# A change to a kernel

A Trainium2 kernel in raw Bass. Each change is traced through the code before it is run; then its result is given, and at the end why.

## The inputs

From the reference program:

~~~python
D_MODEL = 1024
BATCH = 1
SEQ = 256
DEPTH = 1
N_HEADS = 8
N_KV_HEADS = 2
HEAD_DIM = 64
WINDOW = 128
BLOCK = 128
ATTN_Q = N_HEADS * HEAD_DIM
ATTN_KV = N_KV_HEADS * HEAD_DIM
N_BUCKETS = 32
MAX_EXACT = N_BUCKETS // 2
MAX_DISTANCE = 128
GM_WIDTH = 512
GM_GROUPS = 4
GM_GROUP_DIM = GM_WIDTH // GM_GROUPS
GM_CHUNK = 128
IN_WIDTH = ATTN_Q + 2 * ATTN_KV + 2 * GM_WIDTH + 2 * D_MODEL
N_GROUPS = 4
EXPERTS_PER_GROUP = 8
N_EXPERTS = N_GROUPS * EXPERTS_PER_GROUP
TOP_K = 2
D_EXPERT = 512
MOE_BLOCK = 128
EPS = 1e-6
NEG = -1e30
DEPTH_2 = 2
CHUNK = 64
CONV_CH = 512
CONV_WIDTH = 3
GLA_HEADS = 4
GLA_DK = 64
GLA_DV = 128
GLA_KW = GLA_HEADS * GLA_DK
GLA_VW = GLA_HEADS * GLA_DV
GATE_RANK = 16
GATE_NORMALIZER = 16.0
GATE_LOG_MIN = -1.0
MIX_WIDTH = CONV_CH + GLA_VW
IN_WIDTH_2 = 3 * CONV_CH + 2 * GLA_KW + 2 * GLA_VW + GATE_RANK
D_FF = 2816
N_EXPERTS_2 = 8
D_FF_EXPERT = 2816
N_DENSE = (DEPTH_2 + 1) // 2
N_MOE = DEPTH_2 // 2
LN_EPS = 1e-5
RMS_EPS = 1e-6
def setup_inputs(seed=0):
    out = dict(first_inputs(seed))
    for name, value in second_inputs(seed + 1).items():
        if name != "x":
            out[name + "_2"] = value
    return out
def setup_inputs(seed=0):
    import zlib
    import numpy as np
    out = dict(_drawn_inputs(seed))
    spreads = {}
    factors = {'sinks': 4.456,
     'gm_ln_g': 3.038,
     'gm_ln_b': 2.764,
     'b_router_g': 8.0,
     'b_router_e': 3.885,
     'gk_b_2': 7.548,
     'gla_norm_w_2': 5.591}
    for name, (base, spread) in spreads.items():
        noise = np.random.default_rng([zlib.crc32(name.encode()), seed]).standard_normal(out[name].shape)
        drawn = base * np.exp(spread * noise) if base else spread * noise
        out[name] = jnp.asarray(drawn.astype(out[name].dtype))
    for name, factor in factors.items():
        out[name] = (out[name] * factor).astype(out[name].dtype)
    return out
~~~

## The kernel

This version passes the check below. Parts that the changes do not touch are left out, as marked.

~~~python
from contextlib import ExitStack
import math
import numpy as np
import concourse.bass as bass
from concourse import mybir
F32 = mybir.dt.float32
I32 = mybir.dt.int32
ALU = mybir.AluOpType
ACT = mybir.ActivationFunctionType
AX = mybir.AxisListType.X
P = 128
D = 1024
KD = D // P
T = 256
TT = T // P
# ... lines 16 to 19 left out
HEADS, HD, GROUP_HEADS = 8, 64, 4
# ... lines 21 to 24 left out
RMS_EPS = 1e-6
LN_EPS = 1e-5
# ... lines 27 to 34 left out
AW = 6 * D * 2 // (NE1 // 2)
# ... lines 36 to 40 left out
SH1, SC1, G1, SH2, SC2, G2 = range(6)
# ... lines 42 to 51 left out
        self.sem, self.n = sem, 0
# ... lines 53 to 69 left out
def build(nc, a, out):
    with ExitStack() as ctx:
        def sb(name, shape, dt=F32):
            return ctx.enter_context(nc.sbuf_tensor(name, shape, dt))
        def sem(name):
            return ctx.enter_context(nc.semaphore(name))
        ring = sb("ring", [P, SLOTS, SLOT])
        x = sb("x", [P, TT, D])
        hT = sb("hT", [P, KD, T])
# ... lines 79 to 81 left out
        rowB = sb("rowB", [P, 2, D])
        arena = sb("arena", [P, 13824])
        ident = sb("ident", [P, P])
        triu = sb("triu", [P, P])
        chunk_triu = sb("chunk_triu", [P, P])
        chunk_tril = sb("chunk_tril", [P, P])
        colA = sb("colA", [P, 104])
        colB = sb("colB", [P, 96])
# ... lines 90 to 95 stand in the diff
        poscol = sb("poscol", [P, TT], I32)
        relD = sb("relD", [P, BUCKETS * HEADS])
        starts = sb("starts", [P, BUCKETS + 1])
        sinkB = sb("sinkB", [P, HEADS])
# ... lines 100 to 105 stand in the diff
        chosen_by = sb("chosen_by", [P, TT, NE1])
        fits = sb("fits", [P, 2], I32)
        iota = sb("iota", [P, SL])
        ones = sb("ones", [P, P])
        strict = sb("strict", [P, P])
        gkw2 = sb("gkw2", [16, T])
# ... lines 112 to 121 left out
        bias = view(0, HEADS, 384)
# ... lines 123 to 128 left out
        gv = view(7680, TT, 512)
# ... lines 130 to 174 left out
        ps = ctx.enter_context(nc.psum_tensor("ps", [P, 8, CH], F32))
        ring_full = [sem(f"ring_full{i}") for i in range(SLOTS)]
        ring_free = sem("ring_free")
        v_full, v_free, a_full, a_free = sem("v_full"), sem("v_free"), sem("a_full"), sem("a_free")
        PH = [{n: sem(f"{n}_{ph}") for n in ("gate_full", "up_full", "silu_done", "hid_ready", "y_free", "unit_full",
                                             "side_full", "side_free", "pick_ready")}
              for ph in ("moe1", "ffn", "moe2")]
        ada_full, ada_step, row_copied, mod_full = (
# ... lines 183 to 189 stand in the diff
        dist_ready, bias_pool, pool_step = sem("dist_ready"), sem("bias_pool"), sem("pool_step")
        act_step = sem("act_step")
# ... lines 192 to 198 stand in the diff
            sem(s) for s in ("silu_c", "gelu_u", "gelu_v", "sig_ab", "exps_done", "sink_exp", "gk_e", "gk_l",
                             "gla_exp", "silu_gate", "router_exp"))
# ... lines 201 to 210 left out
            return ring[:, s, 2 * KD * FU:3 * KD * FU].rearrange("p (k n) -> p k n", k=2)
        MOE1_SEQ = 12 + 7 + 5
# ... lines 213 to 220 stand in the diff
            r = Ring()
            def load(parts):
                s, _, free = r.take(len(parts))
                if free is not None:
                    sp.wait_ge(ring_free, free)
                at = 0
                for src in parts:
                    kt, n = src.shape[1], src.shape[2]
                    sp.dma_start(ring[:, s, at:at + kt * n].rearrange("p (k n) -> p k n", k=kt), src)\
                      .then_inc(ring_full[s], 16)
                    at += kt * n
# ... lines 232 to 249 left out
            def load_experts(gate, up, down, ne, body_e, units, ada=None):
                body = body_e * units
                at = r.loop(ne // body_e, body)
                with sp.Fori(0, ne // body_e) as i:
                    for j in range(body):
                        if ada is not None and j == 1:
                            sp.wait_ge(ada_step, i * KD + 1)
                            rounds = 6 * D // AW
                            src = ada[bass.ds(i // rounds, 1), :, bass.ds((i % rounds) * AW, AW)]
# ... lines 259 to 301 left out
        def _(pool):
# ... lines 303 to 351 left out
            for b in range(BUCKETS):
# ... lines 353 to 358 left out
                for i, h in enumerate(POOL_HEADS):
                    ins = pool.tensor_tensor(bias[:, h, :], bias[:, h, :], pool_add[i], ALU.add)
# ... lines 361 to 367 left out
            for layer in range(2):
                for one, two in ((a["ln1_g_2"][layer], a["ln1_b_2"][layer]),
                                 (a["ln2_g_2"][layer], a["ln2_b_2"][layer])):
                    pool.wait_ge(H["rows_used"], used)
                    for i, v in enumerate((one, two)):
                        pool.dma_start(rowB[:, i, :], v.partition_broadcast(P)).then_inc(got_rows, 16)
                    used += 1
        @block.scalar
        def _(act):
            def load(dst, src, s):
                act.dma_start(dst, src, allow_slow_non_contiguous=True).then_inc(s, 16)
# ... lines 379 to 385 left out
            load(posrow, a["positions"][0].partition_broadcast(P), got_pos)
            load(poscol[:, :], a["positions"][0].rearrange("(t p) -> p t", p=P), got_pos)
            load(relB, a["rel_bias"].rearrange("b h -> (b h)").partition_broadcast(P), got_pos)
            load(sinkB[:, :], a["sinks"][0].partition_broadcast(P), got_pos)
            ws = prob[:, 0, :].rearrange("p (g s) -> p g s", g=4)
            load(ws, a["gm_w_s"][0].rearrange("g t s -> t g s"), got_spatial)
# ... lines 392 to 397 stand in the diff
            load(b_router[:, 0:4], a["b_router_g"][0].partition_broadcast(P), got_router)
            load(b_router[:, 4:36], a["b_router_e"][0].partition_broadcast(P), got_router)
            def load_layer(layer):
                load(gkw2[:, :], a["gk_w2_2"][layer], got_layer)
                load(gkbB[:, :], a["gk_b_2"][layer].partition_broadcast(P), got_layer)
                load(glnB[:, :], a["gla_norm_w_2"][layer].partition_broadcast(P), got_layer)
            load_layer(0)
            na = [0]
            def group():
                act.wait_ge(a_full, na[0] + 1)
                na[0] += 1
                return 4 + (na[0] - 1) % 4
# ... lines 410 to 419 stand in the diff
                               ACT.Gelu_apprx_tanh).then_inc(a_free, 1)
            for t in range(TT):
                bank = group()
                act.activation(gv[:, t, :], ps[:, bank, :], ACT.Gelu_apprx_tanh).then_inc(a_free, 1)
            for g in range(4):
                bank = group()
                act.activation(gaT[:, 2 * g:2 * g + 2, :], ps[:, bank, :].rearrange("p (a b) -> p a b", a=2),
                               ACT.Sigmoid).then_inc(a_free, 1)
            for g in range(4):
                bank = group()
                act.activation(gbT[:, 2 * g:2 * g + 2, :], ps[:, bank, :].rearrange("p (a b) -> p a b", a=2),
                               ACT.Sigmoid).then_inc(a_free, 1)
            for g in range(6):
# ... lines 433 to 435 left out
                for i in range(nh):
                    w = CH // nh
                    ins = act.activation(prob[:, g, i * w:(i + 1) * w], prob[:, g, i * w:(i + 1) * w], ACT.Exp,
                                         bias=stat[:, 16 + st + i:17 + st + i], accum_out=stat[:, 32 + st + i:33 + st + i])
                ins.then_inc(exps_done, 1)
            act.wait_ge(H["sink_ready"], 1)
            act.activation(stat[:, 64:80], stat[:, 48:64], ACT.Exp).then_inc(sink_exp, 1)
            def experts(layer, q, n, body, cap):
                act.wait_ge(H["fits_ready"], layer + 1)
# ... lines 445 to 461 left out
            def tokens():
                for t in range(TT):
                    for half in range(2):
# ... lines 465 to 470 stand in the diff
            act.activation(rt[:, 144:160], rt[:, 128:144], ACT.Exp).then_inc(router_exp, 1)
# ... lines 472 to 477 stand in the diff
                act.wait_ge(H["gk_abs"], layer + 1)
# ... lines 479 to 481 left out
                bank = group()
                act.activation(ebT, ps[:, bank, :].rearrange("p (a b) -> p a b", a=2), ACT.Exp).then_inc(act_step, 1)
                act.wait_ge(act_step, layer + 1)
                act.activation(enbT, ps[:, bank, :].rearrange("p (a b) -> p a b", a=2), ACT.Exp, scale=-1.0)\
                   .then_inc(a_free, 1)
                bank = group()
                act.activation(er, ps[:, bank, :].rearrange("p (a b) -> p a b", a=2), ACT.Exp).then_inc(a_free, 1)
                na[0] += 4
# ... lines 490 to 495 stand in the diff
                        if j >= 2:
                            act.wait_ge(PH[1]["hid_ready"], j - 1)
# ... lines 498 to 503 stand in the diff
                    act.wait_ge(H["mix_ready"], 3)
                    experts(1, PH[2], NE2 // 4, 4 * U2, CAP2)
        @block.vector
        def _(dve):
            nv, nf = [0], [0]
            def step(ins, name="dve_step", wait=True):
                c = S[name]
                c.n += 1
                ins.then_inc(c.sem, 1)
                if wait:
                    dve.wait_ge(c.sem, c.n)
                return ins
            def group():
                nf[0] += 1
                dve.wait_ge(v_full, nf[0])
                nv[0] += 1
                return (nv[0] - 1) % 4
            def freed(ins):
                ins.then_inc(v_free, 1)
            def freed_wait(ins):
                ins.then_inc(v_free, 1)
                dve.wait_ge(v_free, nv[0])
# ... lines 526 to 566 left out
            def relative_bias(lo, hi):
                base = S["dve_step"].n
                def mask(bk, m):
                    dve.tensor_scalar(m, dist, starts[:, bass.ds(bk, 1)], None, ALU.is_ge).then_inc(H["dve_step"], 1)
                dve.tensor_scalar(mask_v, dist, starts[:, 4 * lo:4 * lo + 1], None, ALU.is_ge).then_inc(H["dve_step"], 1)
                base += 1
                with dve.Fori(0, hi - lo) as r_:
                    for i in range(4):
# ... lines 575 to 578 left out
                        for hd in range(6):
                            ins = dve.scalar_tensor_tensor(
                                out=bias[:, hd, :], in0=m, scalar=relD[:, bass.ds(bk * HEADS + hd, 1)],
                                in1=bias[:, hd, :], op0=ALU.mult, op1=ALU.add)
                        ins.then_inc(H["dve_step"], 1)
                S["dve_step"].n = base + 8 * (hi - lo)
                dve.wait_ge(H["dve_step"], S["dve_step"].n)
            rows_got = 0
# ... lines 587 to 597 left out
            def rms(dst):
                for t in range(TT):
                    step(dve.tensor_tensor_reduce(out=tok[:, t, :], in0=x[:, t, :], in1=x[:, t, :], scale=1.0,
                                                  scalar=0.0, op0=ALU.mult, op1=ALU.add, accum_out=stat[:, 80 + t:81 + t]))
                rstd(stat[:, 82:84], stat[:, 80:82], 1.0 / D, RMS_EPS)
                for t in range(TT):
                    ins = dve.tensor_scalar(dst[:, t, :], x[:, t, :], stat[:, 82 + t:83 + t], None, ALU.mult)
# ... lines 605 to 617 stand in the diff
                return modT[:, m, s * KD:(s + 1) * KD]
            dve.wait_ge(bias_started, 1)
            dve.wait_ge(consts_ready, 1)
            relative_bias(0, EARLY)
            dve.wait_ge(got_x, 16)
# ... lines 623 to 630 stand in the diff
                b = group()
                freed(dve.tensor_copy(qT[:, 2 * g:2 * g + 2, :], bank2(b)))
            b = group()
            freed(dve.tensor_copy(kT, ps[:, b, 0:T]))
            b = group()
# ... lines 636 to 642 stand in the diff
                        at = 84 + 12 * t + 6 * i
                        ins = dve.bn_stats(stat[:, at:at + 6], v[:, t, i * 512:(i + 1) * 512])
                step(ins)
                for t in range(TT):
                    ins = dve.bn_aggr(stat[:, 108 + 2 * t:110 + 2 * t], stat[:, 84 + 12 * t:84 + 12 * t + 6 * m]
                                      .rearrange("p (a b) -> p a b", b=6))
                step(ins)
                step(dve.tensor_copy(stat[:, 80:82], stat[:, 108:112].rearrange("p (a b) -> p a b", b=2)[:, :, 1]))
                rstd(stat[:, 82:84], stat[:, 80:82], 1.0, eps)
# ... lines 652 to 664 stand in the diff
            dve.wait_ge(got_spatial, 32)
            for t in range(TT):
                b = group()
                step(dve.tensor_tensor(tok[:, t, 0:512].rearrange("p (a b) -> p a b", a=4), bank4(b), bsB[:, :, :], ALU.add))
                freed(dve.tensor_tensor(guT[:, :, t * P:(t + 1) * P], guT[:, :, t * P:(t + 1) * P],
# ... lines 670 to 673 left out
            for g in range(6):
# ... lines 675 to 681 left out
                freed_wait(dve.scalar_tensor_tensor(out=pg, in0=ps[:, b, :].rearrange("p (a b) -> p a b", a=nh),
# ... lines 683 to 686 left out
                     "scores_ready")
            for blk in range(2):
# ... lines 689 to 695 stand in the diff
            dve.wait_ge(sink_exp, 1)
            step(dve.tensor_tensor(stat[:, 32:48], stat[:, 32:48], stat[:, 64:80], ALU.add))
# ... lines 698 to 704 left out
            for g in range(6):
                b = group()
                freed_wait(dve.tensor_copy(pT[:, g, :], ps[:, b, :]))
# ... lines 708 to 713 left out
            for g in range(4):
                b = group()
                freed_wait(dve.tensor_tensor(gaT[:, 2 * g:2 * g + 2, :], gaT[:, 2 * g:2 * g + 2, :], bank2(b), ALU.mult))
                ins = dve.tensor_tensor(gaT[:, 2 * g:2 * g + 2, :], gaT[:, 2 * g:2 * g + 2, :],
                                        gbT[:, 2 * g:2 * g + 2, :], ALU.add)
                step(ins, "merged_ready")
            def gated_sum(g, keep, cuts, a_groups=None):
                for i, (c0, c1) in enumerate(cuts):
                    for t in range(TT):
                        if a_groups is not None and i < 2:
                            n = a_groups + 2 * i + t
                            dve.wait_ge(a_full, n + 1)
                            step(dve.tensor_tensor(tok[:, t, c0:c1], ps[:, 4 + n % 4, 0:c1 - c0], gB[:, g, c0:c1],
                                                   ALU.mult))
                            dve.scalar_tensor_tensor(out=x[:, t, c0:c1], in0=x[:, t, c0:c1], scalar=keep,
                                                     in1=tok[:, t, c0:c1], op0=ALU.mult, op1=ALU.add)\
                               .then_inc(a_free, 1)
                            dve.wait_ge(a_free, n + 1)
                            continue
                        b = group()
                        freed_wait(dve.tensor_tensor(tok[:, t, c0:c1], ps[:, b, 0:c1 - c0], gB[:, g, c0:c1], ALU.mult))
                        step(dve.scalar_tensor_tensor(out=x[:, t, c0:c1], in0=x[:, t, c0:c1], scalar=keep,
                                                      in1=tok[:, t, c0:c1], op0=ALU.mult, op1=ALU.add))
# ... lines 737 to 743 stand in the diff
                step(dve.tensor_tensor(dst, src, val.unsqueeze(2).to_broadcast([P, g, n]), ALU.is_equal))
                step(dve.tensor_tensor(dst, dst, rev[:, 8 - n:8].unsqueeze(1).to_broadcast([P, g, n]), ALU.mult))
# ... lines 746 to 752 left out
            freed_wait(dve.tensor_tensor(logits, ps[:, b, 0:72].rearrange("p (a b) -> p a b", a=2),
# ... lines 754 to 816 left out
            def ada_sums(i):
                dve.wait_ge(ada_full, i * 16 + 16)
                for k in range(KD):
                    if k == 0:
                        ins = dve.tensor_scalar(ada_part, ada_w[:, 0, :], csT[:, 1, 0:1], None, ALU.mult)
                    else:
                        ins = dve.scalar_tensor_tensor(out=ada_part, in0=ada_w[:, k, :], scalar=csT[:, 1, k:k + 1],
# ... lines 824 to 830 left out
            def unit(q, u, j, e, last, weight, seq, first):
# ... lines 832 to 837 left out
                if last:
                    dve.wait_ge(ring_free, seq + 1)
                    for t in range(TT):
                        for half in range(2):
# ... lines 842 to 844 left out
                            else:
                                ins = dve.scalar_tensor_tensor(out=dst, in0=ps[:, 2 * t + half, :], scalar=weight(t),
# ... lines 847 to 860 left out
            def experts_slots(q, n, body_e, units, seq, cap, epg, with_ada):
# ... lines 862 to 884 left out
                def combined(i, k):
                    for c in range(4):
                        t, half = c // 2, c % 2
# ... lines 888 to 936 left out
                                                  op0=ALU.mult, op1=ALU.add))
# ... lines 938 to 953 stand in the diff
                for g in range(2):
                    b = group()
                    freed_wait(dve.tensor_copy(ccT[:, 2 * g:2 * g + 2, :], bank2(b)))
                step(dve.memset(zT[:, :, 0:2], 0.0))
                for g in range(2):
                    b = group()
                    freed_wait(dve.tensor_tensor(zT[:, 2 * g:2 * g + 2, 2:T + 2], ccT[:, 2 * g:2 * g + 2, :], bank2(b), ALU.mult))
                for dst in (q2T, k2T, k_tok):
                    b = group()
                    freed_wait(dve.tensor_copy(dst, bank2(b)))
                for t in range(TT):
                    b = group()
                    freed_wait(dve.tensor_copy(v2[:, t, :], ps[:, b, :]))
                b = group()
                freed_wait(dve.tensor_copy(glT, ps[0:16, b, 0:T]))
                step(dve.memset(stat[:, 124:125], 0.0), "glow_ready", wait=False)
                b = group()
                dve.wait_ge(got_layer, 48 * (layer + 1))
                freed_wait(dve.tensor_tensor(gk, bank2(b), gkbB[:, :].unsqueeze(1).to_broadcast([P, 2, T]), ALU.add))
# ... lines 973 to 979 left out
                for tap in range(3):
                    for c in range(4):
                        w = colA[:, 80 + layer * 12 + tap * 4 + c:81 + layer * 12 + tap * 4 + c]
                        src = zT[:, c, tap:tap + T]
                        if tap == 0:
                            ins = dve.tensor_scalar(conv[:, c, :], src, w, None, ALU.mult)
                        else:
                            ins = dve.scalar_tensor_tensor(out=conv[:, c, :], in0=src, scalar=w, in1=conv[:, c, :],
# ... lines 988 to 1002 left out
                for c in range(3):
# ... lines 1004 to 1006 left out
                    else:
                        for f in range(2):
                            ins = dve.scalar_tensor_tensor(out=state[:, c, f, :], in0=state[:, c - 1, f, :],
                                                           scalar=ebT[:, f, c * CK + CK - 1:c * CK + CK],
                                                           in1=ps[:, b, f * DV:(f + 1) * DV], op0=ALU.mult, op1=ALU.add)
                        freed_wait(ins)
                step(dve.memset(stat[:, 126:127], 0.0), "states_ready", wait=False)
                for par in range(2):
                    b = group()
                    freed_wait(dve.tensor_copy(
# ... lines 1017 to 1024 left out
                for t in range(TT):
                    step(dve.tensor_tensor(o8[:, GH * t:GH * t + GH, :], o8[:, GH * t:GH * t + GH, :],
                                           stat[:, 8 + GH * t:8 + GH * t + GH].unsqueeze(2).to_broadcast([P, GH, DV]),
                                           ALU.mult), "o_normed", wait=False)
                step(dve.memset(stat[:, 121:122], 0.0), "layer_used")
                for t in range(TT):
                    b = group()
# ... lines 1032 to 1048 stand in the diff
                    b = group()
                    freed_wait(dve.tensor_copy(r2(0, 8), ps[:, b, 0:16].rearrange("p (a b) -> p a b", a=2)))
                    m1, m2 = rt[:, 310:312], rt[:, 312:314]
                    top2(r2(0, 8), r2(160, 8), r2(176, 8), r2(192, 8), m1, m2, sc2)
                    step(dve.tensor_tensor(rt[:, 16:18], m2, m1, ALU.subtract), wait=False)
# ... lines 1054 to 1061 left out
                    step(dve.tensor_tensor(combine[:, :, 0:8], r2(160, 8), r2(176, 8), ALU.add))
                    slots(1, NE2, CAP2, EPG2)
# ... lines 1064 to 1073 stand in the diff
            r = Ring()
            nv, na = [0], [0]
# ... lines 1076 to 1093 left out
            def gv_():
                if nv[0] >= 4:
                    pe.wait_ge(v_free, nv[0] - 3)
                nv[0] += 1
                return (nv[0] - 1) % 4
            def ga_():
                if na[0] >= 4:
                    pe.wait_ge(a_free, na[0] - 3)
                na[0] += 1
                return 4 + (na[0] - 1) % 4
            def take(dmas=1):
                s, full, _ = r.take(dmas)
                pe.wait_ge(ring_full[s], full)
                return s
            def transposes(src, n, rows_, bank, rid=P):
                for j in range(n):
                    last = tr(ps[0:P, bank, j * rows_:(j + 1) * rows_], src(j), ident[0:rid, 0:rid])
                return last
# ... lines 1112 to 1139 left out
            def gates(m):
                for g in range(2):
                    pe.wait_ge(H["gate_cols"], 2 * m + g + 1)
                    for half in range(2):
                        bank = gv_()
                        for j in range(4):
                            last = mm(ps[:, bank, j * P:(j + 1) * P], colsB[:, 4 * half + j, :], ident[:, :],
                                      start=True, stop=True)
# ... lines 1148 to 1156 stand in the diff
                        last = mm(ps[0:m, bank, i * T:(i + 1) * T], w[:, k, cols(f):cols(f) + m], rhs(k),
                                         start=(k == 0), stop=(k == kt - 1))
# ... lines 1159 to 1164 left out
            def h_rhs(k):
                return hT[:, k, :]
            def h_lhs(k, t):
# ... lines 1168 to 1176 stand in the diff
            for g in range(2):
                feature_major(w, h_rhs, (2 * g, 2 * g + 1), gv_()).then_inc(v_full, 1)
            feature_major(w, h_rhs, (4,), gv_()).then_inc(v_full, 1)
            bank = gv_()
            token_major(h_lhs, w, 0, 640, 768, bank)
            token_major(h_lhs, w, 1, 640, 768, bank, at=P).then_inc(v_full, 1)
            free()
            pe.wait_ge(H["mod_read"], 1)
            s = take()
            for g in range(2):
                feature_major(slot(s, KD, CH), h_rhs, (2 * g, 2 * g + 1), ga_()).then_inc(a_full, 1)
            free()
            s = take()
            for t in range(TT):
                token_major(h_lhs, slot(s, KD, CH), t, 0, CH, ga_()).then_inc(a_full, 1)
            free()
            for c in range(4):
                s = take()
                for g in range(2):
                    feature_major(slot(s, KD, CH), h_rhs, (2 * g, 2 * g + 1), ga_()).then_inc(a_full, 1)
# ... lines 1197 to 1224 left out
            for blk in range(2):
# ... lines 1226 to 1238 left out
                last.then_inc(v_full, 1)
            pe.wait_ge(H["ya_ready"], 1)
            for c in range(2):
                s = take()
                for g in range(2):
                    feature_major(slot(s, 4, CH), lambda k: yaT[:, k, :], (2 * g, 2 * g + 1), gv_(), kt=4)\
                        .then_inc(v_full, 1)
                free()
            pe.wait_ge(H["merged_ready"], 4)
            for c in range(2):
                s = take()
                for t in range(TT):
                    token_major(lambda k, t: gaT[:, k, t * P:(t + 1) * P], slot(s, KD, CH), t, 0, CH, gv_())\
                        .then_inc(v_full, 1)
# ... lines 1253 to 1259 stand in the diff
                for t in range(TT):
                    last = token_major(h_lhs, w, t, 0, n, bank, at=t * n)
                last.then_inc(v_full, 1)
            router(w_router, 36)
            def unit_in(q, s, u, full, j, first):
                pe.wait_ge(ring_full[s], full)
# ... lines 1266 to 1284 left out
            def experts_all(q, at, n, body_e, units, with_ada):
                body = body_e * units
                with pe.Fori(0, n) as i:
# ... lines 1288 to 1290 left out
                    for j in range(body):
                        s, full, _ = at(i, j)
# ... lines 1293 to 1302 left out
            def experts_slots(q, at, n, body_e, units, cap, epg, with_ada):
# ... lines 1304 to 1318 left out
                def combine_(i, k, done, first=False):
                    pe.wait_ge(q["y_free"], done)
                    for c in range(4):
                        t, half = c // 2, c % 2
# ... lines 1323 to 1376 left out
            def experts(layer, q, n, body_e, units, cap, epg, with_ada):
# ... lines 1378 to 1380 left out
                pe.wait_ge(a_free, na[0])
# ... lines 1382 to 1386 left out
            def find_slots(layer, ne):
                for t in range(TT):
                    for half in range(2):
# ... lines 1390 to 1392 left out
                        last.then_inc(a_full, 1)
                pe.wait_ge(H["chosen_ready"], layer + 1)
# ... lines 1395 to 1399 left out
                last.then_inc(v_full, 1)
            find_slots(0, NE1)
# ... lines 1402 to 1411 stand in the diff
                    for g in range(2):
                        feature_major(slot(s, KD, CH), h_rhs, (2 * g, 2 * g + 1), gv_()).then_inc(v_full, 1)
# ... lines 1414 to 1416 left out
                for g in range(2):
                    feature_major(w, h_rhs, (2 * g, 2 * g + 1), gv_()).then_inc(v_full, 1)
                bank = gv_()
                token_major(h_lhs, w, 0, T, 2 * T, bank)
                token_major(h_lhs, w, 1, T, 2 * T, bank, at=T).then_inc(v_full, 1)
                free()
                s = take()
                for t in range(TT):
                    token_major(h_lhs, slot(s, KD, CH), t, 0, CH, gv_()).then_inc(v_full, 1)
# ... lines 1426 to 1428 left out
                for t in range(TT):
                    token_major(h_lhs, w, t, 0, CH, ga_()).then_inc(a_full, 1)
                feature_major(w, h_rhs, (0,), gv_(), cols=lambda f: CH, m=16).then_inc(v_full, 1)
                free()
                pe.wait_ge(H["glow_ready"], layer + 1)
                pe.wait_ge(got_layer, 48 * (layer + 1))
# ... lines 1435 to 1496 left out
                for t in range(TT):
                    pe.wait_ge(H["o_normed"], 2 * layer + t + 1)
                    transposes(lambda j: o_tok[:, t, j * P:(j + 1) * P], 4, P, gv_()).then_inc(v_full, 1)
                pe.wait_ge(H["ya_ready"], 2 + layer)
                for s, t, n, bank in projected:
# ... lines 1502 to 1504 left out
                    last.then_inc(a_full, 1)
                    if t == TT - 1:
                        free()
                for c0, c1 in W_OUT_CUTS[layer][2:]:
                    s = take()
                    for t in range(TT):
                        token_major(lambda k, t: (cbT if k < 4 else ygT)[:, k % 4, t * P:(t + 1) * P],
                                    slot(s, KD, c1 - c0), t, 0, c1 - c0, gv_()).then_inc(v_full, 1)
# ... lines 1513 to 1519 stand in the diff
                    pe.wait_ge(a_free, na[0])
                    prev = None
                    for j in range(U2):
                        s, full, _ = r.take(3)
                        unit_in(PH[1], s, j, full, j, j < 2)
# ... lines 1525 to 1529 left out
                else:
                    router(w_router2, NE2)
                    find_slots(1, NE2)
                    pe.wait_ge(H["mix_ready"], 3)
# ... lines 1534 to 1554 left out
~~~

## The check

Each version is built for the chip and then run in the instruction-level simulator with its race detector on. The run must end, and the outputs must be finite and agree with the reference within bounds. A version can fail by a data race, a semaphore race, a deadlock, NaN or inf, wrong values, a read of memory that it has not written, or a refusal by the build. The simulator fills memory that was never written with NaN and refuses most reads of bytes that still belong to an earlier tile.

## Change 1, to the kernel above

~~~diff
--- before.py
+++ after.py
@@ -90,6 +90,8 @@
         csT = sb("csT", [P, 2, KD])
         modT = sb("modT", [P, 3, 48])
         scale_col = sb("scale_col", [P, KD])
+        shift_col = sb("shift_col", [P, KD])
+        colC = sb("colC", [P, 5, KD])
         w_router = sb("w_router", [P, KD, 36])
         b_router = sb("b_router", [P, 36])
         w_router2 = sb("w_router2", [P, KD, NE2])
@@ -100,6 +102,7 @@
         stat = sb("stat", [P, 128])
         newton = sb("newton", [P, 24])
         rt = sb("rt", [P, 320])
+        vecC = rt[0:5 * KD, 0:P]
         rev = sb("rev", [P, 8])
         combine = sb("combine", [P, TT, NE1 + EPG1])
         slot_of = sb("slot_of", [P, TT, NE1 + EPG1])
@@ -183,7 +186,7 @@
             sem(s) for s in ("ada_full", "ada_step", "row_copied", "mod_full"))
         got_x, got_vec, got_pos, got_spatial, got_router, got_rows = (
             sem(s) for s in ("got_x", "got_vec", "got_pos", "got_spatial", "got_router", "got_rows"))
-        got_layer = sem("got_layer")
+        got_layer, got_gains = sem("got_layer"), sem("got_gains")
         stored = sem("stored")
         consts_step, first_consts, bias_started, consts_ready = (
             sem(s) for s in ("consts_step", "first_consts", "bias_started", "consts_ready"))
@@ -192,7 +195,7 @@
         names = ("cols_ready", "gate_cols", "tokens_normed", "hT_ready", "qkv_ready", "vn_ready", "scores_ready",
                  "probs_ready", "pT_ready", "ya_ready", "yb_ready", "merged_ready", "rows_used", "hT2_used",
                  "router_logits", "glow_ready", "gk_abs", "gk_exp1", "gk_ready", "gla_in", "gla_scores",
-                 "states_ready", "o_normed", "mix_ready", "sink_ready", "dve_step", "layer_used", "x_ready", "mod_read", "chosen_ready", "fits_ready")
+                 "states_ready", "o_normed", "mix_ready", "sink_ready", "dve_step", "layer_used", "x_ready", "mod_read", "scale_ready", "chosen_ready", "fits_ready")
         S = {s: Count(sem(s)) for s in names}
         H = {s: c.sem for s, c in S.items()}
         silu_c, gelu_u, gelu_v, sig_ab, exps_done, sink_exp, gk_e, gk_l, gla_exp, silu_gate, router_exp = (
@@ -213,8 +216,8 @@
         FFN_SEQ = MOE1_SEQ + NE1 * U1 + 9
         MOE2_SEQ = FFN_SEQ + U2 + 8
         C_IN2 = [(0, 512), (512, 1024), (1024, 1536), (1536, 2048), (2048, 2560), (2560, 3088)]
-        A_FIRST = 16
-        A_DECAYS = [A_FIRST + 8 * layer + 4 for layer in range(2)]
+        A_FIRST = 2 + 12 + 2 + 4
+        A_DECAYS = [A_FIRST + 12 * layer + 6 for layer in range(2)]
         W_OUT_CUTS = [[(0, 512), (512, 768), (768, 1024)], [(0, 512), (512, 1024)]]
         @block.sync
         def _(sp):
@@ -392,6 +395,8 @@
             load(bsB[:, :, :], a["gm_b_s"][0].rearrange("g t -> (g t)").partition_broadcast(P)
                  .rearrange("p (g t) -> p g t", g=4), got_spatial)
             load(x[:, :, :], a["x"][0].rearrange("(t p) d -> p t d", p=P), got_x)
+            for i, v in enumerate((a["final_g"], a["ln1_g_2"][0], a["ln1_b_2"][0], a["ln2_g_2"][0], a["ln2_b_2"][0])):
+                load(vecC[i * KD:(i + 1) * KD, :], v.rearrange("(r p) -> r p", p=P), got_gains)
             load(w_router[:, :, 0:4], a["w_router_g"][0].rearrange("(k p) n -> p k n", p=P), got_router)
             load(w_router[:, :, 4:36], a["w_router_e"][0].rearrange("(k p) n -> p k n", p=P), got_router)
             load(w_router2[:, :, :], a["router_w_2"][0].rearrange("(k p) n -> p k n", p=P), got_router)
@@ -410,10 +415,21 @@
             act.wait_ge(H["cols_ready"], 1)
             act.activation(csT[:, 0, :], colA[:, 48:56], ACT.Silu)
             act.activation(csT[:, 1, :], colA[:, 72:80], ACT.Silu).then_inc(silu_c, 1)
+            def transposed(shift):
+                for t in range(TT):
+                    bank = group()
+                    for j in range(4):
+                        ins = act.activation(hT[:, 4 + j, t * P:(t + 1) * P], ps[:, bank, j * P:(j + 1) * P],
+                                             ACT.Identity, scale=scale_col[:, 4 + j:5 + j], bias=shift[:, 4 + j:5 + j])
+                    ins.then_inc(a_free, 1)
+            def sec(s, m=0):
+                return modT[:, m, s * KD:(s + 1) * KD]
             with act.Fori(0, 3) as h:
                 for c in range(4):
                     act.wait_ge(ring_free, h * 4 + (c + 1))
                     act.activation(ada_row[0:1, c % 2, :], ps[0:1, 4 + c % 2, :], ACT.Copy).then_inc(row_copied, 1)
+            act.wait_ge(H["scale_ready"], 1)
+            transposed(sec(SH1))
             for g in range(2):
                 bank = group()
                 act.activation(guT[:, 2 * g:2 * g + 2, :], ps[:, bank, :].rearrange("p (a b) -> p a b", a=2),
@@ -465,6 +481,8 @@
                         bank = group()
                         act.activation(h_tok[:, t, half * CH:(half + 1) * CH], ps[:, bank, :], ACT.Copy)\
                            .then_inc(a_free, 1)
+            act.wait_ge(H["scale_ready"], 2)
+            transposed(sec(SH2))
             tokens()
             act.wait_ge(H["router_logits"], 1)
             act.activation(rt[:, 96:104], rt[:, 80:88], ACT.Exp)
@@ -472,6 +490,7 @@
             act.wait_ge(H["mix_ready"], 1)
             experts(0, PH[0], NE1 // 2, 2 * U1, CAP1)
             for layer in range(2):
+                transposed(shift_col)
                 for t in range(TT):
                     bank = group()
                     act.activation(sg_tok[:, t, :], ps[:, bank, :], ACT.Silu).then_inc(a_free, 1)
@@ -490,6 +509,7 @@
                 if layer == 0:
                     act.wait_ge(H["layer_used"], 1)
                     load_layer(1)
+                    transposed(shift_col)
                     act.wait_ge(H["mix_ready"], 2)
                     for j in range(U2):
                         act.wait_ge(PH[1]["gate_full"], j + 1)
@@ -498,6 +518,7 @@
                         act.activation(silu_g[:, j % 2, :], ps[:, 4 + 2 * (j % 2), :], ACT.Silu)\
                            .then_inc(PH[1]["silu_done"], 1)
                 else:
+                    transposed(sec(SH2, 2))
                     tokens()
                     act.wait_ge(H["router_logits"], 2)
                     act.activation(rt[:, 32:48], rt[:, 16:32], ACT.Exp).then_inc(router_exp, 1)
@@ -605,13 +626,11 @@
                 return ins
             def transposed(scale, shift):
                 for t in range(TT):
-                    for half in range(2):
-                        b = group()
-                        for j in range(4):
-                            k = 4 * half + j
-                            ins = dve.tensor_scalar(hT[:, k, t * P:(t + 1) * P], ps[:, b, j * P:(j + 1) * P],
-                                                    scale[:, k:k + 1], shift[:, k:k + 1], ALU.mult, ALU.add)
-                        freed(ins)
+                    b = group()
+                    for k in range(4):
+                        ins = dve.tensor_scalar(hT[:, k, t * P:(t + 1) * P], ps[:, b, k * P:(k + 1) * P],
+                                                scale[:, k:k + 1], shift[:, k:k + 1], ALU.mult, ALU.add)
+                    freed(ins)
                 dve.wait_ge(v_free, nv[0])
                 step(dve.memset(stat[:, 122:123], 0.0), "hT_ready", wait=False)
             def sec(s, m=0):
@@ -623,8 +642,10 @@
             step(rms(tok), "tokens_normed", wait=False)
             dve.wait_ge(mod_full, 3)
             step(dve.tensor_tensor(modT[:, 0, :], ps[:, 7, 0:48], colA[:, 0:48], ALU.add), "mod_read")
+            b = group()
+            freed_wait(dve.tensor_copy(colC[:, :, :], ps[:, b, 0:5 * KD].rearrange("p (a b) -> p a b", a=5)))
             step(dve.scalar_tensor_tensor(out=scale_col[:, :], in0=sec(SC1), scalar=1.0, in1=colA[:, 56:64],
-                                          op0=ALU.add, op1=ALU.mult))
+                                          op0=ALU.add, op1=ALU.mult), "scale_ready")
             transposed(scale_col, sec(SH1))
             gates(0, 0.0)
             for g in range(2):
@@ -636,7 +657,21 @@
             freed(dve.tensor_copy(v_tok, ps[:, b, 0:T].rearrange("p (a b) -> p a b", a=2)))
             dve.wait_ge(v_free, nv[0])
             step(dve.memset(stat[:, 123:124], 0.0), "qkv_ready", wait=False)
-            def layer_norm(w, v, g, b, eps):
+            def affine(v, g, b):
+                for t in range(TT):
+                    step(dve.tensor_tensor(v[:, t, :], v[:, t, :], g, ALU.mult))
+                    if b is not None:
+                        step(dve.tensor_tensor(v[:, t, :], v[:, t, :], b, ALU.add))
+            def modulate(gain, shift, s_scale, s_shift, m):
+                step(dve.tensor_scalar(scale_col[:, :], sec(s_scale, m), 1.0, None, ALU.add))
+                if shift is None:
+                    step(dve.tensor_copy(shift_col[:, :], sec(s_shift, m)))
+                else:
+                    step(dve.tensor_tensor(shift_col[:, :], scale_col[:, :], shift, ALU.mult))
+                    step(dve.tensor_tensor(shift_col[:, :], shift_col[:, :], sec(s_shift, m), ALU.add))
+                step(dve.tensor_tensor(scale_col[:, :], scale_col[:, :], gain, ALU.mult), "tokens_normed")
+                transposed(scale_col, shift_col)
+            def layer_norm(w, v, eps):
                 m = w // 512
                 for t in range(TT):
                     for i in range(m):
@@ -652,13 +687,12 @@
                 for t in range(TT):
                     step(dve.tensor_scalar(v[:, t, :], v[:, t, :], stat[:, 108 + 2 * t:109 + 2 * t],
                                            stat[:, 82 + t:83 + t], ALU.subtract, ALU.mult))
-                    step(dve.tensor_tensor(v[:, t, :], v[:, t, :], g, ALU.mult))
-                    step(dve.tensor_tensor(v[:, t, :], v[:, t, :], b, ALU.add))
             relative_bias(EARLY, EARLY + 1)
-            dve.wait_ge(a_free, 4)
+            dve.wait_ge(a_free, 6)
             rows_got += 32
             dve.wait_ge(got_rows, rows_got)
-            layer_norm(512, gv, rowB[:, 0, 0:512], rowB[:, 0, 512:1024], RMS_EPS)
+            layer_norm(512, gv, RMS_EPS)
+            affine(gv, rowB[:, 0, 0:512], rowB[:, 0, 512:1024])
             step(dve.memset(stat[:, 124:125], 0.0), "vn_ready")
             step(dve.memset(stat[:, 121:122], 0.0), "rows_used")
             relative_bias(EARLY + 1, 8)
@@ -689,7 +723,7 @@
                 ins = dve.tensor_tensor(stat[:, 48 + 8 * blk:56 + 8 * blk], sinkB[:, :],
                                         stat[:, 16 + 8 * blk:24 + 8 * blk], ALU.add)
             step(ins, "sink_ready")
-            dve.wait_ge(a_free, 12)
+            dve.wait_ge(a_free, 14)
             for g in range(4):
                 b = group()
                 freed(dve.tensor_tensor(gbT[:, 2 * g:2 * g + 2, :], gbT[:, 2 * g:2 * g + 2, :], bank2(b), ALU.mult))
@@ -737,7 +771,7 @@
             gated_sum(0, 1.0, [(0, 512), (512, 1024)])
             step(rms(tok), "tokens_normed", wait=False)
             step(dve.scalar_tensor_tensor(out=scale_col[:, :], in0=sec(SC2), scalar=1.0, in1=colA[:, 64:72],
-                                          op0=ALU.add, op1=ALU.mult))
+                                          op0=ALU.add, op1=ALU.mult), "scale_ready")
             transposed(scale_col, sec(SH2))
             def first_max(dst, src, val, n, scratch, g):
                 step(dve.tensor_reduce(val, src, AX, ALU.max))
@@ -938,16 +972,18 @@
             gated_ffn(1.0)
             rms(x)
             step(dve.memset(stat[:, 126:127], 0.0))
-            rows_got += 16
-            dve.wait_ge(got_rows, rows_got)
-            for t in range(TT):
-                step(dve.tensor_tensor(x[:, t, :], x[:, t, :], rowB[:, 0, :], ALU.mult))
-            step(dve.memset(stat[:, 121:122], 0.0), "rows_used")
             dve.wait_ge(v_free, nv[0])
             for layer in range(2):
-                step(dve.tensor_scalar(scale_col[:, :], sec(SC1, layer + 1), 1.0, None, ALU.add), "tokens_normed")
-                transposed(scale_col, sec(SH1, layer + 1))
+                if layer == 0:
+                    modulate(colC[:, 0, :], None, SC1, SH1, 1)
+                else:
+                    modulate(colC[:, 3, :], colC[:, 4, :], SC1, SH1, 2)
                 gates(layer + 1, 1.0)
+                rows_got += 16 if layer == 0 else 32
+                dve.wait_ge(got_rows, rows_got)
+                dve.wait_ge(a_free, A_DECAYS[layer] - 4)
+                affine(x, rowB[:, 0, :], None if layer == 0 else rowB[:, 1, :])
+                step(dve.memset(stat[:, 121:122], 0.0), "rows_used")
                 for g in range(2):
                     b = group()
                     freed(dve.tensor_copy(cbT[:, 2 * g:2 * g + 2, :], bank2(b)))
@@ -1032,17 +1068,24 @@
                     freed_wait(dve.tensor_copy(ygT[:, :, t * P:(t + 1) * P], bank4(b)))
                 step(dve.memset(stat[:, 120:121], 0.0), "ya_ready", wait=False)
                 gated_sum(0, ALPHA, W_OUT_CUTS[layer], A_DECAYS[layer])
-                def norm_x():
+                def gain_x():
                     nonlocal rows_got
                     rows_got += 32
                     dve.wait_ge(got_rows, rows_got)
-                    layer_norm(D, x, rowB[:, 0, :], rowB[:, 1, :], LN_EPS)
-                norm_x()
-                step(dve.memset(stat[:, 121:122], 0.0), "rows_used")
-                step(dve.tensor_scalar(scale_col[:, :], sec(SC2, layer + 1), 1.0, None, ALU.add), "tokens_normed")
-                transposed(scale_col, sec(SH2, layer + 1))
+                    affine(x, rowB[:, 0, :], rowB[:, 1, :])
+                layer_norm(D, x, LN_EPS)
+                if layer == 0:
+                    modulate(colC[:, 1, :], colC[:, 2, :], SC2, SH2, 1)
+                else:
+                    gain_x()
+                    step(dve.memset(stat[:, 121:122], 0.0), "rows_used")
+                    step(dve.tensor_scalar(scale_col[:, :], sec(SC2, 2), 1.0, None, ALU.add), "tokens_normed")
+                    transposed(scale_col, sec(SH2, 2))
                 if layer == 0:
                     step(dve.memset(stat[:, 124:125], 0.0), "mix_ready")
+                    dve.wait_ge(a_free, A_DECAYS[layer] + 6)
+                    gain_x()
+                    step(dve.memset(stat[:, 121:122], 0.0), "rows_used")
                     for j in range(U2):
                         unit(PH[1], j, j, 0, j == U2 - 1, None, FFN_SEQ + j, j < 2)
                 else:
@@ -1064,10 +1107,9 @@
                     step(dve.memset(stat[:, 120:121], 0.0), "mix_ready")
                     experts(1, PH[2], NE2 // 4, 4, U2, MOE2_SEQ, CAP2, EPG2, False)
                 gated_ffn(ALPHA)
-                norm_x()
-                if layer == 0:
-                    step(dve.memset(stat[:, 121:122], 0.0), "rows_used")
-                else:
+                layer_norm(D, x, LN_EPS)
+                if layer == 1:
+                    gain_x()
                     step(dve.memset(stat[:, 121:122], 0.0), "x_ready")
         @block.tensor
         def _(pe):
@@ -1148,9 +1190,12 @@
                         last.then_inc(v_full, 1)
             def token_transposes(src):
                 for t in range(TT):
-                    for half in range(2):
-                        transposes(lambda j: src[:, t, (4 * half + j) * P:(4 * half + j + 1) * P], 4, P, gv_())\
-                            .then_inc(v_full, 1)
+                    for half, (bank, full) in enumerate(((gv_(), v_full), (ga_(), a_full))):
+                        transposes(lambda j: src[:, t, (4 * half + j) * P:(4 * half + j + 1) * P], 4, P, bank)\
+                            .then_inc(full, 1)
+            def hT_ready(n):
+                pe.wait_ge(H["hT_ready"], n)
+                pe.wait_ge(a_free, na[0])
             def feature_major(w, rhs, tiles, bank, cols=lambda f: f * P, kt=KD, m=P):
                 for i, f in enumerate(tiles):
                     for k in range(kt):
@@ -1168,9 +1213,11 @@
                 return hT[:, k, t * P:(t + 1) * P]
             ada()
             pe.wait_ge(consts_ready, 1)
+            pe.wait_ge(got_gains, 80)
+            pe.transpose(ps[:, gv_(), 0:5 * KD], vecC, ident[0:5 * KD, 0:5 * KD]).then_inc(v_full, 1)
             pe.wait_ge(H["tokens_normed"], 1)
             token_transposes(tok)
-            pe.wait_ge(H["hT_ready"], 1)
+            hT_ready(1)
             gates(0)
             s = take(10)
             w = slot(s, KD, 768)
@@ -1253,7 +1300,7 @@
                 free()
             pe.wait_ge(H["tokens_normed"], 2)
             token_transposes(tok)
-            pe.wait_ge(H["hT_ready"], 2)
+            hT_ready(2)
             pe.wait_ge(got_router, 80)
             def router(w, n):
                 bank = gv_()
@@ -1402,10 +1449,9 @@
             pe.wait_ge(H["mix_ready"], 1)
             experts(0, PH[0], NE1 // 2, 2, U1, CAP1, EPG1, True)
             for layer in range(2):
-                pe.wait_ge(H["rows_used"], 2 + 2 * layer)
                 pe.wait_ge(H["tokens_normed"], 3 + 2 * layer)
                 token_transposes(x)
-                pe.wait_ge(H["hT_ready"], 3 + 2 * layer)
+                hT_ready(3 + 2 * layer)
                 gates(layer + 1)
                 for c in range(3):
                     s = take()
@@ -1513,7 +1559,7 @@
                     free()
                 pe.wait_ge(H["tokens_normed"], 4 + 2 * layer)
                 token_transposes(x)
-                pe.wait_ge(H["hT_ready"], 4 + 2 * layer)
+                hT_ready(4 + 2 * layer)
                 if layer == 0:
                     pe.wait_ge(H["mix_ready"], 2)
                     pe.wait_ge(v_free, nv[0])
~~~

### Trace

**Step 1. The hunks in order.**
- New SBUF tensors `shift_col` [128,8] and `colC` [128,5,8]; `vecC` is an alias, `rt[0:40, 0:128]`.
- New semaphores `got_gains` and `scale_ready`.
- `A_FIRST` goes 16 → 20; `A_DECAYS` becomes `A_FIRST + 12*layer + 6`, so 26 and 38.
- ACT: five loads into `vecC`; a new `transposed` writing `hT[:, 4:8]` from banks 4–7; six calls to it.
- DVE: `transposed` keeps k = 0..3 and one v group per t. `colC` is copied from PSUM. `scale_col` writes signal `scale_ready`.
- DVE: `layer_norm` loses its gains; `affine`, `modulate` and `gain_x` apply them later. Constants 4 → 6 and 12 → 14. The `rows_used` and `got_rows` sites move.
- PE: a gains transpose; `token_transposes` alternates `gv_` and `ga_`; `hT_ready(n)` also waits `a_free`; the `rows_used` wait is removed.

**Step 2. The gain columns.** Each `load(vecC[i * KD:(i + 1) * KD, :], ...)` fills 8 partitions × 128 columns. Five loads cover all 40 rows and raise `got_gains` by 5 × 16 = 80, which PE awaits in full. `pe.transpose(ps[:, gv_(), 0:5 * KD], vecC, ident[0:5 * KD, 0:5 * KD])` maps [40,128] to [128,40], fp32, operands from partition 0, after `consts_ready`. It takes v group 4, bank 0. DVE's matching `group()` waits `v_full` 5 and copies 40 columns from bank 0, viewed as [5,8]. Numbers agree. Could `rt` be rewritten under it? The printed writers of `rt` come with the router, behind later PE results. The omitted lines show no other user either way.

**Step 3. Banks 4 and 5 at the start.** Question: does the first `ga_()` overwrite a bank still read by the `ada_row` copies? ACT reads `ps[0:1, 4 + c % 2, :]` and increments `row_copied`. PE's `ada()` body is left out, so the wait there cannot be quoted. The printed lines offer a second route, though. `pe.wait_ge(H["tokens_normed"], 1)` does not itself follow ACT, but `mod_full` 3 is produced from the copied rows. That work lies inside `ada()`, ahead of the transposes in PE order, so its last round must have followed all twelve copies for its values to be right. Bank 7 holds the 48 columns until `mod_read`; the first a groups use 4 and 5, and the next two (6, 7) come after `pe.wait_ge(H["mod_read"], 1)`. Bank 7 is therefore not overwritten early.

**Step 4. First transposed round.** PE: t=0 takes v bank 1 and a bank 4; t=1 takes v bank 2 and a bank 5. DVE takes v groups 5 and 6, so banks 1 and 2. ACT waits `scale_ready` 1, then a groups 0 and 1, banks 4 and 5. `scale_ready` is attached to the `scale_col` write, and `modT[:, 0, :]` finished earlier through the waited step `mod_read`. So the scale and the `sec(SH1)` bias are both ready. An ACTIVATE takes [128,1] pointer operands for scale and bias, and PSUM input is allowed, so the operands are legal (the Trainium skill, ScalarE: Activation LUTs). ACT's Fori ends before this, needing only PE's rounds. No cycle appears.

**Step 5. PE reading hT.** `hT_ready(1)` waits for DVE's marker and `a_free` ≥ `na[0]` = 2. ScalarE is strict FIFO by the TensorE page, and the increment sits on the fourth activation of t=1. Both halves are covered. As to overwriting hT in later rounds, ACT starts only after `a_full` from transposes issued behind PE's older matmuls, and matmuls complete in program order.

**Step 6. Counting a groups.** Transposes 0–1, gelu u 2–3, gelu v 4–5, ga 6–9, gb 10–13. DVE's waits of 6 and 14 match the ends of gelu v and gb. The second transposes are 14–15 and tokens 16–19, giving 20 = `A_FIRST`. Layer 0: transposes 20–21, sg 22–23, ebT 24, er 25, gated sum 26–29, transposes 30–31. Layer 1 begins at 32: transposes 32–33, sg 34–35, 36, 37, gated sum 38–41, transposes 42–43, tokens 44–47. `A_DECAYS` 26 and 38 match, and `na[0] += 4` on ACT skips DVE's four. Any absolute count in an omitted line cannot be checked.

**Step 7. Increments of a_free by two engines.** DVE raises 27..30 in layer 0, each after `a_full` n+1. ACT's next increments, 31 and 32, follow transposes that PE issues after `tokens_normed` 4, which DVE raises after its own waits. They are ordered, so no wait can be met by the wrong engine here.

**Step 8. Second round and scale_col reuse.** PE's `tokens_normed` 2 precedes the new `scale_col`, and ACT holds for `scale_ready` 2. DVE overwrites the old columns only after `a_free` 14, past groups 0–1. The next overwrite, layer 0's `modulate`, comes after router data that PE made behind `hT_ready(2)` with `a_free` 16.

**Step 9. Layer rounds without a scale wait on ACT.** Is `transposed(shift_col)` early? In `modulate` each `shift_col` step is waited and the last `scale_col` write raises `tokens_normed`. PE waits 3, 4, 5 or 6, transposes, then raises `a_full`, which ACT awaits. The layer 1 form also carries `tokens_normed` on its `scale_col` write. Reuse of the columns follows DVE's waits: 22 before the SC2 round, `26 + 6` = 32 before layer 1, `38 - 4` = 34 before the last.

**Step 10. x rewritten under the transposes.** `affine(x, ...)` rewrites x that PE reads for both halves. `transposed` waits `v_free` up to its own groups, closing half 0. `a_free` 22, 32 and 34 mean ACT has consumed half 1 of both t, so those PE reads ended. In layer 1's second round the gain precedes `tokens_normed`. The removed `rows_used` wait on PE guarded the gained x; PE now wants the ungained x, and `tokens_normed` follows the normalising steps.

**Step 11. Arithmetic.** Layer 0 first: xn·g(1+sc)+sh, with `colC[:, 0]` = final_g. Its second: (xn·g+b)(1+sc)+sh; the shift multiplies by `scale_col` before the gain enters, as needed, with colC 1 and 2 = ln1. Layer 1 first uses 3 and 4 = ln2 of layer 0. The residual x gets its gain before `gated_sum` and before the FFN units, so no gain is lost or doubled.

**Step 12. Rows.** Consumption runs 32, 16, 32, 32, 32, 32: gm, final_g, ln1 l0, ln2 l0 (top of layer 1), ln1 l1, ln2 l1, the pool's order. `rows_used` gives 1, 2, 3, 4, 5 for the five reloads. `gain_x` in layer 0 comes after `mix_ready` 2, with ACT's 32 raised before ACT waits on `mix_ready`. That order cannot lock.

**Step 13. Banks after the experts.** PE now uses banks 4 and 5 at `token_transposes(x)`, soon after the expert phase used 4–7. `tokens_normed` 3 or 5 follows DVE's use of the gate and up results, which follows ACT's silu reads. No collision is left.

**Step 14. Weighing.** No fault was found. The riskiest new access is the in-place gain on x beside PE's transposes, closed by `dve.wait_ge(a_free, A_DECAYS[layer] - 4)` and its `+ 6` sibling. Residual doubt lies in the omitted `ada()` and in absolute counts not printed. The forecast is a pass.

Verdict before the run: it passes the check (chance of passing: 86 in 100).

### Result

The version passed the check.

## Why change 1 passed

A near version failed with a data race:

~~~text
RaceCondition: Single-core race (core 0)
WRITE(x) without proper synchronization with prior op READ(x) which is PE instruction #3741, but this WRITE is only synchronized with PE instructions through #3740.
Prior Instruction I-6864 :  PE Matmult out=[dt.float32@ps_set+3584:[[4096, 128], [1, 128]]] in=[dt.float32@ident_set:[[128, 128], [1, 128]], dt.float32@x_set+1536:[[2048, 128], [1, 128]]] start_tensor_calc=True stop_tensor_calc=True is_transpose=True tile_size=(128, 128) tile_position=(0, 0) 
[cut]
~~~

From that version to this one:

~~~diff
--- before.py
+++ after.py
@@ -982,4 +982,5 @@
                 rows_got += 16 if layer == 0 else 32
                 dve.wait_ge(got_rows, rows_got)
+                dve.wait_ge(a_free, A_DECAYS[layer] - 4)
                 affine(x, rowB[:, 0, :], None if layer == 0 else rowB[:, 1, :])
                 step(dve.memset(stat[:, 121:122], 0.0), "rows_used")
@@ -1083,4 +1084,5 @@
                 if layer == 0:
                     step(dve.memset(stat[:, 124:125], 0.0), "mix_ready")
+                    dve.wait_ge(a_free, A_DECAYS[layer] + 6)
                     gain_x()
                     step(dve.memset(stat[:, 121:122], 0.0), "rows_used")
~~~

The easiest place to break is layer 0's second transposed round. DVE's `transposed` waits only for its own v groups, so it knows PE through half 0. Half 1 goes to ACT by `a_full`, yet `gain_x()` then rewrites x, which PE still reads for half 1. The line that keeps it right is `dve.wait_ge(a_free, A_DECAYS[layer] + 6)`: 26 + 6 = 32, the count after a groups 30 and 31.

The near version lacks it. The message's READ is `x_set+1536`: t = 1, column 512, the first block of half 1. It writes `ps_set+3584`, 3584 / 512 = bank 7, which is group 31 (4 + 31 % 4). DVE was synchronised only through #3740, likely half 0's last transpose. The WRITE is likely `affine` inside `gain_x()`.

The near version also lacks `dve.wait_ge(a_free, A_DECAYS[layer] - 4)`. At those sites t = 1 is group 21 or 33, bank 5, so the named pair is not there. `gates(layer + 1, 1.0)` stands between, and PE issues its gates after half 1, so that call likely orders the pair already; DVE's body is left out. Dropping only that wait is not run.

The deciding rule is the message's: a write needs synchronisation with the prior read. The group counts come from the code.

The trace in hindsight. The forecast was right. Step 10 decided it, with the counts of step 6: 22, 32 and 34 lie past both half-1 groups of their rounds, recounted as 20–21, 30–31 and 32–33. The near run confirms that x under half 1 was the real risk, at the `+ 6` site.



Step 3 rested on the omitted `ada()`, step 13 on omitted expert code, and step 2 on unseen users of `rt`. The pass settles for the simulator that these gave no reported fault. It also settles the doubt over omitted absolute counts there; nothing about the chip follows.

To carry over. When half of a transpose's output moves to another engine, check each later in-place write of the source: the writer needs a wait that covers PE's reads for that half too, such as one on the other engine's count, by group number, or on work that PE issues after that half.
